# Regrouping of the chunk stages in the RWKV core into two full PSUM banks plus one sampled chunk

A Trainium2 kernel in raw Bass, reviewed for correctness before it was run.

## The reference

~~~python
import jax, jax.numpy as jnp
from jax import lax
import numpy as np
D_MODEL = 1024
BATCH = 1
SEQ = 1024
DEPTH = 2
DEC_BATCH = 8
DEC_SEQ = 8
PAST_LEN = 1024
PAGE_SIZE = 128
N_MIXERS = 2
N_A = (DEPTH + 1) // 2
N_B = DEPTH // 2
RW_HEAD = 64
RW_HEADS = D_MODEL // RW_HEAD
RW_DECAY_LORA = 64
RW_AAA_LORA = 64
RW_GATE_LORA = 160
RW_GN_EPS = 64e-5
ATT_GROUPS = ((128, 1), (512, 4), (2048, 16))
N_GROUPS = 3
ATT_HEADS = 8
ATT_HEAD_DIM = 64
ATT_WIDTH = ATT_HEADS * ATT_HEAD_DIM
ATT_SCALE = ATT_HEAD_DIM ** -0.5
ROT_DIM = ATT_HEAD_DIM // 4
ROPE_THETA = 500000.0
D_FF = 2816
CONV_W = 3
NORM_EPS = 1e-6
F32 = jnp.float32
kernel_name = 'hybrid_rwkv7_dilated_swa_convffn_step'
def rmsnorm(x, g):
    xf = x.astype(F32)
    y = xf * lax.rsqrt(jnp.mean(xf * xf, axis=-1, keepdims=True) + NORM_EPS)
    return (y * g.astype(F32)).astype(x.dtype)
def rope(x, pos):
    half = ROT_DIM // 2
    inv = jnp.power(ROPE_THETA, -jnp.arange(half, dtype=F32) / half)
    ang = pos.astype(F32)[:, None] * inv[None, :]
    cos = jnp.cos(ang)[None, :, None, :]
    sin = jnp.sin(ang)[None, :, None, :]
    xf = x.astype(F32)
    x1, x2 = xf[..., :half], xf[..., half:ROT_DIM]
    out = jnp.concatenate([x1 * cos - x2 * sin, x2 * cos + x1 * sin, xf[..., ROT_DIM:]], axis=-1)
    return out.astype(x.dtype)
def rwkv7_mix(xn, shift_prev, s0, p):
    (mu, wr, wk, wv, wo, w0, w1, w2, a0, a1, a2, g1, g2, k_k, k_a, r_k, lnx_g, lnx_b) = p
    b, t, d = xn.shape
    h, n = RW_HEADS, RW_HEAD
    prev = jnp.concatenate([shift_prev[:, None, :].astype(xn.dtype), xn[:, :-1]], axis=1)
    xx = prev - xn
    xr, xw, xk, xv, xa, xg = [xn + xx * mu[i] for i in range(6)]
    r = xr @ wr
    k = xk @ wk
    v = xv @ wv
    w = -jax.nn.softplus(-(w0 + jnp.tanh(xw @ w1) @ w2)) - 0.5
    a = jax.nn.sigmoid(a0 + (xa @ a1) @ a2)
    g = jax.nn.sigmoid(xg @ g1) @ g2
    heads = lambda z: z.reshape(b, t, h, n).astype(F32)
    kk = heads(k * k_k)
    kk = kk / jnp.maximum(jnp.linalg.norm(kk, axis=-1, keepdims=True), 1e-12)
    k = k * (1 + (a - 1) * k_a)
    r_h, k_h, v_h, a_h = heads(r), heads(k), heads(v), heads(a)
    decay = jnp.exp(-jnp.exp(heads(w)))
    def step(S, inp):
        r_t, d_t, k_t, v_t, kk_t, a_t = inp
        sk = jnp.einsum('bhvk,bhk->bhv', S, kk_t)
        S = (S * d_t[:, :, None, :] - sk[..., None] * (kk_t * a_t)[:, :, None, :]
             + v_t[..., None] * k_t[:, :, None, :])
        return S, jnp.einsum('bhvk,bhk->bhv', S, r_t)
    tm = lambda z: jnp.swapaxes(z, 0, 1)
    s_fin, ys = lax.scan(step, s0.astype(F32),
                         (tm(r_h), tm(decay), tm(k_h), tm(v_h), tm(kk), tm(a_h)))
    y = tm(ys)
    mean = jnp.mean(y, axis=-1, keepdims=True)
    var = jnp.mean(jnp.square(y - mean), axis=-1, keepdims=True)
    y = ((y - mean) * lax.rsqrt(var + RW_GN_EPS)).reshape(b, t, d) * lnx_g + lnx_b
    bonus = jnp.sum(r_h * k_h * r_k, axis=-1, keepdims=True) * v_h
    y = (y + bonus.reshape(b, t, d)).astype(xn.dtype)
    out = (y * g) @ wo
    return out, xn[:, -1], s_fin.astype(s0.dtype)
def dilated_group_prompt(q, k, v, window, dil):
    b, s, h, e = q.shape
    blk = window // dil
    n_sub = s // dil
    nb = -(-n_sub // blk)
    lp = nb * blk
    def sub(z):
        z = z.reshape(b, n_sub, dil, h, e).transpose(0, 2, 1, 3, 4)
        return jnp.pad(z, ((0, 0), (0, 0), (0, lp - n_sub), (0, 0), (0, 0)))
    def band(z):
        z = jnp.pad(sub(z), ((0, 0), (0, 0), (blk, 0), (0, 0), (0, 0))).reshape(b, dil, nb + 1, blk, h, e)
        return jnp.concatenate([z[:, :, :-1], z[:, :, 1:]], axis=3)
    qb = sub(q).reshape(b, dil, nb, blk, h, e)
    kb, vb = band(k), band(v)
    sc = jnp.einsum('bdnqhe,bdnkhe->bdnqhk', qb, kb, preferred_element_type=F32) * ATT_SCALE
    qi = jnp.arange(blk)[:, None]
    kj = jnp.arange(2 * blk)[None, :]
    dist = qi + blk - kj
    kidx = jnp.arange(nb)[:, None, None] * blk + kj[None] - blk
    valid = (dist >= 0)[None] & (dist <= blk)[None] & (kidx >= 0)
    sc = jnp.where(valid[None, None, :, :, None, :], sc, -jnp.inf)
    lse = jax.nn.logsumexp(sc, axis=-1)
    pr = jnp.exp(sc - lse[..., None])
    o = jnp.einsum('bdnqhk,bdnkhe->bdnqhe', pr, vb.astype(F32))
    o = o.reshape(b, dil, lp, h, e)[:, :, :n_sub].transpose(0, 2, 1, 3, 4).reshape(b, s, h, e)
    lse = lse.reshape(b, dil, lp, h)[:, :, :n_sub].transpose(0, 2, 1, 3).reshape(b, s, h)
    return o, lse
def dilated_group_sample(q, k_all, v_all, window, dil, offset):
    t = q.shape[1]
    nk = window // dil + 1
    idx = offset + jnp.arange(t)[:, None] - dil * jnp.arange(nk)[None, :]
    valid = idx >= 0
    idx = jnp.maximum(idx, 0)
    kg = jnp.take(k_all, idx, axis=1)
    vg = jnp.take(v_all, idx, axis=1)
    sc = jnp.einsum('bthe,btjhe->bthj', q, kg, preferred_element_type=F32) * ATT_SCALE
    sc = jnp.where(valid[None, :, None, :], sc, -jnp.inf)
    lse = jax.nn.logsumexp(sc, axis=-1)
    pr = jnp.exp(sc - lse[..., None])
    o = jnp.einsum('bthj,btjhe->bthe', pr, vg.astype(F32))
    return o, lse
def dilated_attention(xn, pos, bufs, wqkv, wo):
    b, t, _ = xn.shape
    qkv = (xn @ wqkv).reshape(b, t, 3, N_GROUPS, ATT_HEADS, ATT_HEAD_DIM)
    outs, lses, new = [], [], []
    for gi in range(N_GROUPS):
        window, dil = ATT_GROUPS[gi]
        q = rope(qkv[:, :, 0, gi], pos)
        k = rope(qkv[:, :, 1, gi], pos)
        v = qkv[:, :, 2, gi]
        if bufs is None:
            o, lse = dilated_group_prompt(q, k, v, window, dil)
            keep = min(window, t)
            new.append(jnp.stack([k[:, t - keep:], v[:, t - keep:]], axis=2))
        else:
            buf = bufs[gi].astype(k.dtype)
            k_all = jnp.concatenate([buf[:, :, 0], k], axis=1)
            v_all = jnp.concatenate([buf[:, :, 1], v], axis=1)
            o, lse = dilated_group_sample(q, k_all, v_all, window, dil, buf.shape[1])
            new.append(jnp.stack([k, v], axis=2))
        outs.append(o)
        lses.append(lse)
    wts = jax.nn.softmax(jnp.stack(lses), axis=0)
    o = jnp.sum(wts[..., None] * jnp.stack(outs), axis=0)
    y = o.reshape(b, t, ATT_WIDTH).astype(xn.dtype) @ wo
    return y, new
def conv_ffn(xn, prev, wup, cw, cb, wdown):
    t = xn.shape[1]
    hid = xn @ wup
    hp = jnp.concatenate([prev.astype(hid.dtype), hid], axis=1)
    c = cb
    for j in range(CONV_W):
        c = c + hp[:, j:j + t] * cw[j]
    gate, val = jnp.split(c, 2, axis=-1)
    out = (jax.nn.gelu(gate, approximate=True) * val) @ wdown
    return out, hp[:, t:]
def run_trunk(x, pos, shift0, wkv0, kv_bufs, conv0, norm_g, rw, at_wqkv, at_wo, ff):
    new_shift, new_wkv, new_conv = [], [], []
    new_kv = [[], [], []]
    ia = 0
    ib = 0
    for layer in range(DEPTH):
        g = norm_g[layer]
        hn = rmsnorm(x, g[0])
        if layer % N_MIXERS == 0:
            mo, sh, st = rwkv7_mix(hn, shift0[ia], wkv0[ia], [p[ia] for p in rw])
            new_shift.append(sh)
            new_wkv.append(st)
            ia += 1
        else:
            bufs = None if kv_bufs is None else [buf[ib] for buf in kv_bufs]
            mo, kvs = dilated_attention(hn, pos, bufs, at_wqkv[ib], at_wo[ib])
            for gi in range(N_GROUPS):
                new_kv[gi].append(kvs[gi])
            ib += 1
        x = x + rmsnorm(mo, g[1])
        hn = rmsnorm(x, g[2])
        fo, cs = conv_ffn(hn, conv0[layer], ff[0][layer], ff[1][layer], ff[2][layer], ff[3][layer])
        new_conv.append(cs)
        x = x + rmsnorm(fo, g[3])
    kv_out = [jnp.stack(kv) for kv in new_kv]
    return x, jnp.stack(new_shift), jnp.stack(new_wkv), kv_out, jnp.stack(new_conv)
def setup_inputs(seed: int = 0) -> dict:
    key = jax.random.key(seed)
    ks = iter(jax.random.split(key, 64))
    nrm = lambda shape, scale=1.0: jax.random.normal(next(ks), shape, F32) * scale
    D = D_MODEL
    H, N = RW_HEADS, RW_HEAD
    F2 = 2 * D_FF
    wl = [min(w, PAST_LEN) for (w, _) in ATT_GROUPS]
    kvshape = lambda L: (N_B, DEC_BATCH, L, 2, ATT_HEADS, ATT_HEAD_DIM)
    return {
        'x_prompt': nrm((BATCH, SEQ, D)),
        'x_sample': nrm((DEC_BATCH, DEC_SEQ, D)),
        'state_shift': nrm((N_A, DEC_BATCH, D)),
        'state_wkv': nrm((N_A, DEC_BATCH, H, N, N), 0.3),
        'cache_kv_w128': nrm(kvshape(wl[0])),
        'cache_kv_w512': nrm(kvshape(wl[1])),
        'cache_kv_w2048': nrm(kvshape(wl[2])),
        'state_conv': nrm((DEPTH, DEC_BATCH, CONV_W - 1, F2)),
        'norm_g': 1.0 + nrm((DEPTH, 4, D), 0.05),
        'rw_mu': jax.random.uniform(next(ks), (N_A, 6, D), F32),
        'rw_wr': nrm((N_A, D, D), D ** -0.5),
        'rw_wk': nrm((N_A, D, D), D ** -0.5),
        'rw_wv': nrm((N_A, D, D), D ** -0.5),
        'rw_wo': nrm((N_A, D, D), D ** -0.5),
        'rw_w0': nrm((N_A, D), 0.5),
        'rw_w1': nrm((N_A, D, RW_DECAY_LORA), D ** -0.5),
        'rw_w2': nrm((N_A, RW_DECAY_LORA, D), 0.3 * RW_DECAY_LORA ** -0.5),
        'rw_a0': nrm((N_A, D), 0.5),
        'rw_a1': nrm((N_A, D, RW_AAA_LORA), D ** -0.5),
        'rw_a2': nrm((N_A, RW_AAA_LORA, D), 0.3 * RW_AAA_LORA ** -0.5),
        'rw_g1': nrm((N_A, D, RW_GATE_LORA), D ** -0.5),
        'rw_g2': nrm((N_A, RW_GATE_LORA, D), RW_GATE_LORA ** -0.5),
        'rw_kk': 0.85 + nrm((N_A, D), 0.05),
        'rw_ka': 1.0 + nrm((N_A, D), 0.05),
        'rw_rk': nrm((N_A, H, N), 0.1),
        'rw_lnx_g': 1.0 + nrm((N_A, D), 0.05),
        'rw_lnx_b': nrm((N_A, D), 0.02),
        'at_wqkv': nrm((N_B, D, 3 * N_GROUPS * ATT_WIDTH), D ** -0.5),
        'at_wo': nrm((N_B, ATT_WIDTH, D), ATT_WIDTH ** -0.5),
        'ff_wup': nrm((DEPTH, D, F2), D ** -0.5),
        'ff_conv_w': nrm((DEPTH, CONV_W, F2), CONV_W ** -0.5),
        'ff_conv_b': nrm((DEPTH, F2), 0.02),
        'ff_wdown': nrm((DEPTH, D_FF, D), D_FF ** -0.5),
    }
def reference(x_prompt, x_sample, state_shift, state_wkv, cache_kv_w128, cache_kv_w512,
              cache_kv_w2048, state_conv, norm_g, rw_mu, rw_wr, rw_wk, rw_wv, rw_wo,
              rw_w0, rw_w1, rw_w2, rw_a0, rw_a1, rw_a2, rw_g1, rw_g2, rw_kk, rw_ka, rw_rk,
              rw_lnx_g, rw_lnx_b, at_wqkv, at_wo, ff_wup, ff_conv_w, ff_conv_b, ff_wdown):
    rw = (rw_mu, rw_wr, rw_wk, rw_wv, rw_wo, rw_w0, rw_w1, rw_w2, rw_a0, rw_a1, rw_a2,
          rw_g1, rw_g2, rw_kk, rw_ka, rw_rk, rw_lnx_g, rw_lnx_b)
    ff = (ff_wup, ff_conv_w, ff_conv_b, ff_wdown)
    dt = x_prompt.dtype
    bp, tp = x_prompt.shape[0], x_prompt.shape[1]
    ts = x_sample.shape[1]
    pos_p = jnp.arange(tp, dtype=jnp.int32)
    y_prompt, p_shift, p_wkv, p_kv, p_conv = run_trunk(
        x_prompt, pos_p,
        jnp.zeros((N_A, bp, D_MODEL), dt),
        jnp.zeros((N_A, bp, RW_HEADS, RW_HEAD, RW_HEAD), dt),
        None,
        jnp.zeros((DEPTH, bp, CONV_W - 1, 2 * D_FF), dt),
        norm_g, rw, at_wqkv, at_wo, ff)
    pos_s = PAST_LEN + jnp.arange(ts, dtype=jnp.int32)
    y_sample, s_shift, s_wkv, s_kv, s_conv = run_trunk(
        x_sample, pos_s, state_shift, state_wkv,
        (cache_kv_w128, cache_kv_w512, cache_kv_w2048), state_conv,
        norm_g, rw, at_wqkv, at_wo, ff)
    return (y_prompt, y_sample, p_shift, p_wkv, p_kv[0], p_kv[1], p_kv[2], p_conv,
            s_shift, s_wkv, s_kv[0], s_kv[1], s_kv[2], s_conv)
_drawn_inputs = setup_inputs
def setup_inputs(seed=0):
    import zlib
    import numpy as np
    out = dict(_drawn_inputs(seed))
    spreads = {}
    factors = {}
    for name, (base, spread) in spreads.items():
        noise = np.random.default_rng([zlib.crc32(name.encode()), seed]).standard_normal(out[name].shape)
        drawn = base * np.exp(spread * noise) if base else spread * noise
        out[name] = __import__('jax').numpy.asarray(drawn.astype(out[name].dtype))
    for name, factor in factors.items():
        out[name] = (out[name] * factor).astype(out[name].dtype)
    return out
~~~

## The kernel before

This version passed the check below.

Parts that the change does not touch are left out, as marked.

~~~python
from contextlib import ExitStack
import numpy as np
import concourse.bass as bass
from concourse import mybir
F32 = mybir.dt.float32
ACT = mybir.ActivationFunctionType
ALU = mybir.AluOpType
AX = mybir.AxisListType
D, SEQ, NB, NS = 1024, 1024, 8, 8
P = 128
KT = D // P
T = SEQ + NB * NS
DFF = 2816
FT = DFF // P
PAIRS, HD, C = D // 128, 64, 64
NCH = T // C
GROUPS3 = ((128, 1), (512, 4), (2048, 16))
AP_ = 4
EPS, GN_EPS = 1e-6, 64e-5
DEC = float(np.exp(-0.5))
SCALE = HD ** -0.5
NEG = -1e30
TB = [(0, 384), (384, 384), (768, 320)]
class Machine:
    def __init__(self, nc, ctx):
        self.nc = nc
        sb = lambda n, w: ctx.enter_context(nc.sbuf_tensor("sb_" + n, [P, w], F32))
# ... lines 28 to 36 left out
        self.ps = ctx.enter_context(nc.psum_tensor("ps", [P, 8, 512], F32))
        self.norm_sems = [ctx.enter_context(nc.semaphore(f"norm_{n}")) for n in (
# ... lines 39 to 42 left out
def tiles(region, start, count, width):
    return region[:, start:start + count * width].rearrange("p (n w) -> p n w", w=width)
def load_constants(m, a):
    nc = m.nc
    with ExitStack() as ctx:
        loaded = ctx.enter_context(nc.semaphore("const_loaded"))
# ... lines 49 to 109 left out
def ffn(m, a, layer):
    nc = m.nc
    PADW = SEQ + 2 + NB * (NS + 2)
    with ExitStack() as ctx:
        sem = lambda n: ctx.enter_context(nc.semaphore(f"ff{layer}_{n}"))
# ... lines 115 to 188 left out
        def _(act):
# ... lines 190 to 194 left out
            with act.Fori(0, FT // 2) as i:
                for s in range(2):
                    act.wait_ge(wload[s], i * 48 + 48)
                    act.wait_ge(conv, i * 4 + 2 * s + 1)
                    for q in range(2):
# ... lines 200 to 202 left out
                        for b, (t0, n) in enumerate(TB):
                            act.wait_ge(up, i * 12 + 6 * s + 3 * q + b + 1)
                            src = m.ps[:, 3 * q + b, 0:n]
                            if b < 2:
                                act.activation(row[:, 2 + t0:2 + t0 + n], src, ACT.Copy).then_inc(padded, 1)
                            else:
                                act.activation(row[:, 2 + t0:2 + SEQ], src[:, 0:SEQ - t0], ACT.Copy)
                                act.activation(pview(row)[:, :, 2:2 + NS],
# ... lines 211 to 250 left out
def dense(m, name, w, kt, rhs, out):
    nc = m.nc
    with ExitStack() as ctx:
        sem = lambda n: ctx.enter_context(nc.semaphore(f"{name}_{n}"))
# ... lines 255 to 288 left out
def store_y(m, a):
    nc = m.nc
    with ExitStack() as ctx:
        stored = ctx.enter_context(nc.semaphore("y_stored"))
# ... lines 293 to 297 left out
def rwkv_inputs(m, a, scratch):
    nc = m.nc
    L1 = 64 + 64 + 160
    MIXES = (("w", 1), ("a", 4), ("g", 5), ("r", 0), ("k", 2), ("v", 3))
    NU = 3 * PAIRS
    with ExitStack() as ctx:
        sem = lambda n: ctx.enter_context(nc.semaphore(f"in_{n}"))
# ... lines 305 to 357 left out
                for k in range(KT):
                    if j >= 2:
                        dve.wait_ge(product, (3, 6, 12, 12 + 24, 12 + 48)[j - 2])
                    dve.scalar_tensor_tensor(out=mix[j % 2][:, k, :], in0=xx[:, k, :], scalar=mu[:, row, k:k + 1],
                                             in1=m.H[:, k, :], op0=ALU.mult, op1=ALU.add).then_inc(mixed, 1)
        @block.tensor
        def _(pe):
            u = 0
            for j, cols in enumerate(((0, 64), (64, 128), (128, 256), (256, 288))):
                src = (0, 1, 0, 0)[j]
                lo = 64 if j == 1 else 0
                if j == 0:
                    pe.wait_ge(params, 48)
                for b, (t0, n) in enumerate(TB):
                    if j >= 2:
                        pe.wait_ge(copied, 3 * (j - 2) + b + 1)
                    for k in range(KT):
                        if b == 0 and j < 3:
                            pe.wait_ge(mixed, 8 * j + k + 1)
                        mm = pe.matmul(m.ps[lo:lo + cols[1] - cols[0], 3 * (j % 2) + b, 0:n],
                                       l1[:, k, cols[0]:cols[1]], mix[src][:, k, t0:t0 + n],
                                       start=(k == 0), stop=(k == KT - 1))
                    mm.then_inc(product, 1)
            for j in range(3):
                with pe.Fori(0, PAIRS // 2) as i:
                    for s in range(2):
                        pe.wait_ge(wload[s], i * 16 + (16 + 64 * j))
                        pe.wait_ge(mixed, 32 + 8 * j)
                        for b, (t0, n) in enumerate(TB):
                            pe.wait_ge(copied, i * 6 + (24 * j + 3 * s + 6 + b + 1))
                            for k in range(KT):
                                mm = pe.matmul(m.ps[:, 3 * s + b, 0:n], wt[s][:, k, :],
                                               mix[(j + 1) % 2][:, k, t0:t0 + n],
                                               start=(k == 0), stop=(k == KT - 1))
                            mm.then_inc(product, 1)
        @block.scalar
        def _(act):
            for j, (tile, lo, rows, func) in enumerate(((0, 0, 64, ACT.Tanh), (0, 64, 64, ACT.Copy),
                                                        (1, 0, 128, ACT.Sigmoid), (2, 0, 32, ACT.Sigmoid))):
                for b, (t0, n) in enumerate(TB):
                    act.wait_ge(product, 3 * j + b + 1)
                    act.activation(lora[lo:lo + rows, tile, t0:t0 + n], m.ps[lo:lo + rows, 3 * (j % 2) + b, 0:n],
                                   func).then_inc(copied, 1)
            with act.Fori(0, NU // 2) as i:
                for s in range(2):
                    for b, (t0, n) in enumerate(TB):
                        act.wait_ge(product, i * 6 + (12 + 3 * s + b + 1))
                        act.activation(stage[:, s, t0:t0 + n], m.ps[:, 3 * s + b, 0:n], ACT.Copy).then_inc(copied, 1)
def rwkv_core(m, a, scratch):
    nc = m.nc
    G3 = [(0, 6), (6, 12), (12, NCH)]
    PC = NCH - 1
    SC = NCH - 1
    with ExitStack() as ctx:
        sem = lambda n: ctx.enter_context(nc.semaphore(f"rw_{n}"))
        consts, zeroed, loaded, prep_d, prep_a, bdin, copies, full, outd, outa, am, stp, std, masked, out_s, done = (
            sem(n) for n in ("consts", "zeroed", "loaded", "prep_d", "prep_a", "bdin", "copies", "psum_full", "dve_out",
                             "act_out", "level_mask", "state_psum", "state", "batch_masked",
                             "state_out", "pair_done"))
        row = lambda reg, n: reg[:, n * T:(n + 1) * T]
        ch = lambda t: t.rearrange("p (c s) -> p c s", s=C)
        V, G, RKR, Rt, Qt, Kk = (row(m.big, 10 + n) for n in range(6))
        SG, A, LS = (row(m.big, 19 + n) for n in range(3))
        EP, EI, Xs, Ts = (row(m.w, n) for n in range(4))
        lora = tiles(m.big, 16 * T, 3, T)
        offs = {"tmp": 0}
        def small(w):
            o = offs["tmp"]
            offs["tmp"] += w
            assert offs["tmp"] <= 5216
            return m.tmp[:, o:o + w]
        reset = small(T)
        lm = small(6 * C).rearrange("p (l j) -> p l j", l=6)
        ms = small(4 * C).rearrange("p (l j) -> p l j", l=4)
        two, bones = small(C), small(P)
        zeros, mean64 = m.w[:, 5 * T:5 * T + HD], m.w[:, 5 * T + HD:5 * T + HD + P]
        rowb = small(NB)
        lw2 = small(4 * P).rearrange("p (n j) -> p n j", n=4)
        pv = small(8)
        pend = small(PC + NB)
        qm = small(NB * (C + NS))
        sout = small(9 * HD).rearrange("p (n v) -> p n v", n=9)
        sbc = small(NB * HD).rearrange("p (b v) -> p b v", b=NB)
        Bc, Kc, Yc, ATc, KQc, Hc, Ec, BTc = (ch(row(m.x, n)) for n in range(8))
        KTc, VTc, QTc, BVc, Sc, Uc, AMc, RBc, RKc, Nc = (ch(row(m.big, n)) for n in range(10))
        Xc, Tc, Vc, Wc, Gc = ch(Xs), ch(Ts), ch(V), ch(LS), ch(Xs)
        YT, YC, SQ2, RS2, BB = EI, Xs, EP, A, Ts
        um, vm = Kk[:, 0:NB * HD].rearrange("p (b v) -> p b v", b=NB), SG[:, 0:NB * HD].rearrange("p (b v) -> p b v", b=NB)
        Qch, Rch = ch(Qt), ch(Rt)
        PW0, PA0, PKK, PKA, PRK, PLG, PLB = range(7)
        col = lambda j: pv[:, j:j + 1]
        bc = lambda ap, n: ap.unsqueeze(1).broadcast_to([ap.shape[0], n, ap.shape[1]])
        halves = ((0, 64), (64, 128))
        heads = (slice(0, 64), slice(64, 128))
        def bank(st, g, lo=0, hi=P, c0=0, c1=None):
            n = G3[g][1] - G3[g][0] if c1 is None else c1
            return m.ps[lo:hi, 3 * (st % 2) + g, c0 * C:n * C].rearrange("p (c s) -> p c s", s=C)
        TAKER = {"sig": "a", "a": "a", "g": "a", "kn": "d", "at": "d", "kq": "d", "rb": "d", "rk": "d", "bt": "a",
                 "kt": "a", "vt": "a", "qt": "a", "bv": "a", "t0": "d"}
        for l in range(1, 6):
            TAKER[f"t{l}"] = "d"
# ... lines 459 to 462 left out
        ORDER = list(TAKER)
        NST = len(ORDER)
# ... lines 465 to 467 left out
        def taken(st, g):
            who = TAKER[st]
            return 3 * sum(TAKER[x] == who for x in ORDER[:idx[st]]) + g + 1
        def wait_full(eng, i, st, g):
            eng.wait_ge(full, i * (3 * NST) + (3 * idx[st] + g + 1))
        def wait_taken(eng, i, st, g):
            sem, count = (outd, i * nd + taken(st, g)) if TAKER[st] == "d" else (outa, i * na + taken(st, g))
            eng.wait_ge(sem, count)
        block = ctx.enter_context(nc.Block())
# ... lines 477 to 494 left out
        def _(pool):
# ... lines 496 to 499 left out
            for i in range(PAIRS):
                for l in range(6):
                    for g, (c0, c1) in enumerate(G3):
                        if l == 0:
                            wait_taken(pool, i, "at", g)
                            wait_full(pool, i, "bt", g)
                        else:
                            wait_full(pool, i, f"t{l - 1}", g)
                            if l == 1:
# ... lines 509 to 512 left out
                wait_full(pool, i, "Y", 2)
                pool.tensor_tensor(um, bc(Uc[:, SC, :], NB), rowb.unsqueeze(2).broadcast_to([P, NB, HD]), ALU.mult)
                pool.tensor_tensor(vm, bc(VTc[:, SC, :], NB), rowb.unsqueeze(2).broadcast_to([P, NB, HD]),
                                   ALU.mult).then_inc(masked, 1)
        @block.scalar
        def _(act):
            for i in range(PAIRS):
                act.wait_ge(loaded, i * 96 + 96)
                for st, dst, func, bias in (("sig", SG, ACT.Sigmoid, PW0), ("a", A, ACT.Sigmoid, PA0), ("g", G, ACT.Copy, None)):
                    for g, (t0, n) in enumerate(TB):
                        wait_full(act, i, st, g)
                        src = m.ps[:, 3 * (idx[st] % 2) + g, 0:n]
                        if bias is None:
                            act.activation(dst[:, t0:t0 + n], src, func).then_inc(outa, 1)
                        else:
                            act.activation(dst[:, t0:t0 + n], src, func, bias=col(bias)).then_inc(outa, 1)
                act.wait_ge(prep_d, i * 7 + 1)
# ... lines 530 to 536 left out
                act.drain()
                act.activation(pend[:, 0:PC], EP[:, C - 1:SEQ:C], ACT.Copy)
                act.activation(pend[:, PC:PC + NB], EP[:, SEQ + NS - 1:T:NS], ACT.Copy).then_inc(prep_a, 1)
                act.wait_ge(prep_d, i * 7 + 7)
                dst = qm.rearrange("p (b x) -> p b x", x=C + NS)[:, :, 0:NS]
                act.activation(dst, Qt[:, SEQ:T].rearrange("p (b s) -> p b s", b=NB), ACT.Copy).then_inc(copies, 1)
                def out(st, dst, scale=1.0):
                    for g, (c0, c1) in enumerate(G3):
                        wait_full(act, i, st, g)
                        act.activation(dst[:, c0:c1, :], bank(idx[st], g), ACT.Copy, scale=scale).then_inc(outa, 1)
# ... lines 547 to 549 left out
                out("qt", QTc)
                out("bv", BVc)
                out("G", Gc, scale=-1.0)
                out("U", Uc, scale=-1.0)
                for g, (t0, n) in enumerate(TB):
                    wait_full(act, i, "Y", g)
                    act.activation(YT[:, t0:t0 + n], m.ps[:, 3 * (idx["Y"] % 2) + g, 0:n], ACT.Copy).then_inc(outa, 1)
                wait_taken(act, i, "mean", 2)
                act.activation(SQ2, YC, ACT.Square).then_inc(prep_a, 1)
                for g, (t0, n) in enumerate(TB):
                    wait_full(act, i, "var", g)
                    act.activation(RS2[:, t0:t0 + n], m.ps[:, 3 * (idx["var"] % 2) + g, 0:n], ACT.Sqrt,
                                   bias=m.eps[:, 1:2]).then_inc(outa, 1)
        @block.vector
        def _(dve):
            dve.nop().then_inc(done, 1)
            dve.wait_ge(zeroed, 1)
            dve.wait_ge(consts, 8 * 16)
            for i in range(PAIRS):
                dve.wait_ge(loaded, i * 96 + 96)
                dve.tensor_scalar(Qt, Kk, col(PKK), None, ALU.mult).then_inc(prep_d, 1)
                wait_taken(dve, i, "sig", 2)
                dve.tensor_tensor_scan(LS, reset, SG, 0.0, ALU.mult, ALU.add)
                dve.drain()
                dve.tensor_tensor(SG, LS, SG, ALU.subtract).then_inc(prep_d, 1)
                wait_taken(dve, i, "a", 2)
                dve.tensor_scalar(Ts, A, -1.0, col(PKA), ALU.add, ALU.mult)
                dve.drain()
                dve.scalar_tensor_tensor(out=Kk, in0=Ts, scalar=1.0, in1=Kk, op0=ALU.add, op1=ALU.mult)
                dve.drain()
                dve.scalar_tensor_tensor(out=RKR, in0=Rt, scalar=col(PRK), in1=Kk, op0=ALU.mult,
                                         op1=ALU.mult).then_inc(prep_d, 1)
                for g, (t0, n) in enumerate(TB):
                    wait_full(dve, i, "kn", g)
                    dve.tensor_scalar(EI[:, t0:t0 + n], m.ps[:, 3 * (idx["kn"] % 2) + g, 0:n], 1e-24, None,
                                      ALU.max).then_inc(outd, 1)
                dve.wait_ge(prep_a, i * 7 + 2)
                dve.reciprocal(Xs, EI)
                dve.drain()
                dve.tensor_tensor(Qt, Qt, Xs, ALU.mult).then_inc(prep_d, 1)
                dve.wait_ge(prep_d, i * 7 + 4)
                dve.tensor_tensor(A, A, Qt, ALU.mult).then_inc(prep_d, 1)
                dve.wait_ge(prep_a, i * 7 + 6)
                dve.wait_ge(prep_d, i * 7 + 5)
                dve.tensor_tensor(Rt, Rt, EP, ALU.mult).then_inc(prep_d, 1)
                dve.tensor_tensor(Qt, Qt, SG, ALU.mult).then_inc(prep_d, 1)
                dve.tensor_tensor(Bc, ch(A), ch(EI), ALU.mult)
                dve.tensor_tensor(Kc, ch(Kk), ch(EI), ALU.mult).then_inc(bdin, 1)
                def split(g):
                    c0, c1 = G3[g]
                    return [(c0, c1, 0)] if g < 2 else [(c0, PC, 0), (SC, SC + 1, 1)]
                for st, which, dst in (("at", 0, ATc), ("kq", 0, KQc), ("rb", 1, RBc), ("rk", 1, RKc)):
                    for g, (c0, c1) in enumerate(G3):
                        wait_full(dve, i, st, g)
                        for s0, s1, sampled in split(g):
                            mask = ms[:, which + 2 * sampled, :]
                            ins = dve.tensor_tensor(dst[:, s0:s1, :], bank(idx[st], g, 0, P, s0 - c0, s1 - c0),
                                                    bc(mask, s1 - s0), ALU.mult)
                        ins.then_inc(outd, 1)
                for g, (c0, c1) in enumerate(G3):
                    dve.wait_ge(am, i * 18 + g + 1)
                    dve.tensor_tensor(Yc[:, c0:c1, :], bc(two, c1 - c0), AMc[:, c0:c1, :], ALU.subtract)
                    wait_full(dve, i, "t0", g)
                    dve.tensor_tensor(Xc[:, c0:c1, :], bc(two, c1 - c0), bank(idx["t0"], g), ALU.subtract).then_inc(outd, 1)
                for l in range(1, 6):
                    for g, (c0, c1) in enumerate(G3):
                        wait_full(dve, i, f"t{l}", g)
                        dve.tensor_copy(Tc[:, c0:c1, :], bank(idx[f"t{l}"], g)).then_inc(outd, 1)
                    for st, dst in ((f"x{l}", Xc), (f"y{l}", Yc)):
                        if st in idx:
                            for g, (c0, c1) in enumerate(G3):
                                wait_full(dve, i, st, g)
                                dve.tensor_tensor(dst[:, c0:c1, :], dst[:, c0:c1, :], bank(idx[st], g),
                                                  ALU.subtract).then_inc(outd, 1)
                for g, (c0, c1) in enumerate(G3):
                    wait_full(dve, i, "H", g)
                    dve.tensor_copy(Hc[:, c0:c1, :], bank(idx["H"], g)).then_inc(outd, 1)
                for g, (c0, c1) in enumerate(G3):
                    wait_full(dve, i, "E", g)
                    dve.tensor_tensor(Ec[:, c0:c1, :], bc(two, c1 - c0), bank(idx["E"], g), ALU.subtract).then_inc(outd, 1)
                for g, (c0, c1) in enumerate(G3):
                    c1 = min(c1, PC)
                    wait_full(dve, i, "N", g)
                    dve.tensor_tensor(Nc[:, c0:c1, :], bank(idx["N"], g, 0, P, 0, c1 - c0),
                                      pend[:, c0:c1].unsqueeze(2).broadcast_to([P, c1 - c0, HD]), ALU.mult).then_inc(outd, 1)
                wait_taken(dve, i, "N", 2)
                dve.tensor_copy(Sc[:, 0, :], Nc[:, 0, :]).then_inc(std, 1)
                for c in range(1, PC):
                    dve.wait_ge(stp, i * 16 + c)
                    dst = Sc[:, c, :] if c < PC - 1 else sout[:, 8, :]
                    dve.scalar_tensor_tensor(out=dst, in0=m.ps[:, 6 + c % 2, 0:HD], scalar=pend[:, c:c + 1],
                                             in1=Nc[:, c, :], op0=ALU.mult, op1=ALU.add).then_inc(std, 1)
                for g, (c0, c1) in enumerate(G3):
                    wait_full(dve, i, "W", g)
                    dve.tensor_tensor(Wc[:, c0:c1, :], BVc[:, c0:c1, :], bank(idx["W"], g), ALU.add).then_inc(outd, 1)
                for g, (t0, n) in enumerate(TB):
                    wait_full(dve, i, "mean", g)
                    dve.tensor_tensor(YC[:, t0:t0 + n], YT[:, t0:t0 + n], m.ps[:, 3 * (idx["mean"] % 2) + g, 0:n],
                                      ALU.subtract).then_inc(outd, 1)
                dve.wait_ge(stp, i * 16 + 16)
                dve.tensor_tensor(sout[:, 0:NB, :], m.ps[:, 6, :].rearrange("p (b v) -> p b v", b=NB), sbc, ALU.add)
                dve.drain()
                dve.tensor_tensor(sout[:, 0:NB, :], sout[:, 0:NB, :],
                                  pend[:, PC:PC + NB].unsqueeze(2).broadcast_to([P, NB, HD]), ALU.mult).then_inc(std, 1)
                wait_taken(dve, i, "var", 2)
                dve.reciprocal(SQ2, RS2)
                dve.drain()
                dve.scalar_tensor_tensor(out=YC, in0=YC, scalar=col(PLG), in1=SQ2, op0=ALU.mult, op1=ALU.mult)
                for g, (t0, n) in enumerate(TB):
                    wait_full(dve, i, "bonus", g)
                    dve.tensor_tensor(BB[:, t0:t0 + n], V[:, t0:t0 + n], m.ps[:, 3 * (idx["bonus"] % 2) + g, 0:n],
                                      ALU.mult).then_inc(outd, 1)
                wait_taken(dve, i, "bonus", 2)
                dve.wait_ge(out_s, i * 16 + 16)
                dve.scalar_tensor_tensor(out=YC, in0=YC, scalar=col(PLB), in1=BB, op0=ALU.add, op1=ALU.add)
                dve.drain()
                dve.tensor_tensor(m.H[:, bass.ds(i, 1), :].rearrange("p a t -> p (a t)"), YC, G, ALU.mult).then_inc(done, 1)
        @block.tensor
        def _(pe):
            pe.wait_ge(zeroed, 1)
            pe.wait_ge(consts, 8 * 16)
            for i in range(PAIRS):
                def free(st, g):
                    if idx[st] >= 2:
                        wait_taken(pe, i, ORDER[idx[st] - 2], g)
                def blocks(st, parts):
                    for g, (t0, n) in enumerate(TB):
                        free(st, g)
                        for q, (lhs, rhs) in enumerate(parts):
                            mm = pe.matmul(m.ps[:, 3 * (idx[st] % 2) + g, 0:n], lhs, rhs[:, t0:t0 + n],
                                           start=(q == 0), stop=(q == len(parts) - 1))
                        mm.then_inc(full, 1)
                def chunks(st, parts, before=None, last=NCH):
                    for g, (c0, c1) in enumerate(G3):
                        free(st, g)
                        if before is not None:
                            before(g)
                        for c in range(c0, min(c1, last)):
                            for q, (lhs, rhs) in enumerate(parts):
                                for r in heads:
                                    mm = pe.matmul(m.ps[r, 3 * (idx[st] % 2) + g, (c - c0) * C:(c - c0 + 1) * C], lhs[r, c, :],
                                                   rhs[r, c, :] if len(rhs.shape) == 3 else rhs[r],
                                                   start=(q == 0), stop=(q == len(parts) - 1))
                        mm.then_inc(full, 1)
# ... lines 694 to 710 left out
                for l in range(1, 6):
                    def ready_t(g):
                        pe.wait_ge(am, i * 18 + 3 * l + g + 1)
                        wait_taken(pe, i, f"x{l - 1}" if l > 1 else "t0", g)
                    chunks(f"t{l}", [(AMc, Xc)], ready_t)
                    def ready_x(g):
# ... lines 717 to 724 left out
                wait_taken(pe, i, "E", 2)
                for c in range(1, PC):
                    pe.wait_ge(std, i * 17 + c)
                    for r in heads:
                        mm = pe.matmul(m.ps[r, 6 + c % 2, 0:HD], Ec[r, c, :], Sc[r, c - 1, :], start=True, stop=True)
                    mm.then_inc(stp, 1)
                pe.wait_ge(std, i * 17 + PC)
                pe.wait_ge(copies, i * 1 + 1)
                for g, (c0, c1) in enumerate(G3):
                    free("W", g)
                    for c in range(c0, c1):
                        for r in heads:
                            dst = m.ps[r, 3 * (idx["W"] % 2) + g, (c - c0) * C:(c - c0 + 1) * C]
                            if c == 0:
                                mm = pe.matmul(dst, Qch[r, 0, :], zeros[r], start=True, stop=True)
                            elif c < PC:
                                mm = pe.matmul(dst, Qch[r, c, :], Sc[r, c - 1, :], start=True, stop=True)
                            else:
                                for b in range(NB):
                                    mm = pe.matmul(dst, qm[r, b * C:(b + 1) * C], sbc[r, b, :], start=(b == 0), stop=(b == NB - 1))
                    mm.then_inc(full, 1)
                chunks("U", [(Yc, Wc)], lambda g: wait_taken(pe, i, "W", g))
                for g, (c0, c1) in enumerate(G3):
                    free("Y", g)
                    wait_taken(pe, i, "U", g)
                    for c in range(c0, c1):
                        sampled = c == SC
                        if sampled:
                            for r in heads:
# ... lines 754 to 757 left out
                        for q, (lhs, rhs) in enumerate(((Sc, Rch), (Uc, RBc), (VTc, RKc))):
                            if q == 0 and (sampled or c == 0):
                                continue
                            for r in heads:
                                mm = pe.matmul(m.ps[r, 3 * (idx["Y"] % 2) + g, (c - c0) * C:(c - c0 + 1) * C],
                                               lhs[r, c - 1 if q == 0 else c, :], rhs[r, c, :],
                                               start=(q == (c == 0)) and not sampled, stop=(q == 2), skip_group_check=sampled)
                    mm.then_inc(full, 1)
# ... lines 766 to 770 left out
                for q, (lhs, rhs) in enumerate(((BTc, um), (KTc, vm))):
                    for r in heads:
                        mm = pe.matmul(m.ps[r, 6, :], lhs[r, SC, :], rhs[r].rearrange("p b v -> p (b v)"), start=(q == 0), stop=(q == 1))
                mm.then_inc(stp, 1)
                pe.wait_ge(prep_a, i * 7 + 7)
                blocks("var", [(mean64, SQ2)])
                blocks("bonus", [(bones, RKR)])
AO_TILE = 13
def prompt_attention(m, a, scratch):
    nc = m.nc
    with ExitStack() as ctx:
        sem = lambda n: ctx.enter_context(nc.semaphore(f"pa_{n}"))
# ... lines 783 to 789 left out
        Q, K, V, R = bt(0), bt(1), bt(2), bt(3)
        NMZ = [tiles(m.big, (4 + 3 * g) * T, 3, T) for g in range(3)]
        AO = tiles(m.big, AO_TILE * T, AP_, T)
        Vt = m.big[:, 17 * T:17 * T + 8 * P].rearrange("p (n j) -> p n j", n=8)
        COS, SIN = bt(18), bt(19)
        SM = [m.big[:, (20 * T + s * 1024):(20 * T + s * 1024 + 512)].rearrange("p (h k) -> p h k", h=2) for s in range(2)]
        PT = [m.big[:, (20 * T + s * 1024 + 512):(20 * T + s * 1024 + 1024)].rearrange("p (h k q) -> p h k q", h=2, k=2)
# ... lines 797 to 803 left out
        def tok(ap, g, i):
            if g == 0:
                return ap[..., i * P:(i + 1) * P]
            if g == 1:
                lead = "p" if len(ap.shape) == 2 else "p c"
                return ap[..., 0:SEQ].rearrange(f"{lead} (n j r) -> {lead} n r j", n=2, r=4)[..., i // 4, i % 4, :]
            lead = "p" if len(ap.shape) == 2 else "p c"
            return ap[..., 0:SEQ].rearrange(f"{lead} (j r) -> {lead} r j", r=16)[..., 2 * i:2 * i + 2, :]
        def stationary(ap, g, i):
            if g < 2:
                return [(slice(0, P), tok(ap, g, i))]
            one = ap[:, 0:SEQ].rearrange("p (j r) -> p r j", r=16)
            return [(slice(64 * r, 64 * r + 64), one[:, 2 * i + r, :]) for r in range(2)]
        def before(g, i):
            return (i - 1 if g == 0 and i else i - 4 if g == 1 and i >= 4 else None)
        block = ctx.enter_context(nc.Block())
        @block.sync
# ... lines 821 to 839 left out
        def _(pe):
            pe.sem_inc(proj, 45)
            pe.wait_ge(consts, 64)
            with pe.Fori(0, AP_) as i:
                for g in range(3):
# ... lines 845 to 857 left out
                    if g:
                        pe.wait_ge(pt, i * 24 + 8 * g)
                    else:
                        pe.wait_ge(merged, i * 1 + 1)
                    product(0, 0, Q)
# ... lines 863 to 869 left out
                    for i8 in range(8):
                        for rows, lhs in stationary(V, g, i8):
                            dst = m.ps[rows, 6 + i8 // 4, (i8 % 4) * P:(i8 % 4 + 1) * P]
                            if g < 2:
                                mm = pe.transpose(dst, lhs, m.ident[:, :])
                            else:
                                mm = pe.matmul(dst, lhs, m.ident[:, :], start=True, stop=True)
                        if i8 % 4 == 3:
# ... lines 878 to 880 left out
                    def scores(n):
                        if n >= 2:
                            pe.wait_ge(biased, i * 24 + 8 * g + n - 1)
                        for h in range(2):
                            r = slice(64 * h, 64 * h + 64)
                            for q, kt in ((0, before(g, n)), (1, n)):
                                if kt is None:
                                    continue
                                lhs = tok(Q[r], g, n) if g < 2 else R[r, n * P:(n + 1) * P]
                                mm = pe.matmul(m.ps[:, 2 * (n % 2) + h, q * P:(q + 1) * P], lhs, tok(K[r], g, kt),
                                               start=True, stop=True)
# ... lines 892 to 927 left out
        def _(act):
            with act.Fori(0, AP_) as i:
                for g in range(3):
# ... lines 931 to 938 left out
                    def exps(n):
                        act.wait_ge(maxed, i * 24 + 8 * g + n + 1)
                        lo = 0 if before(g, n) is not None else P
                        for h in range(2):
                            ins = act.activation(SM[n % 2][:, h, lo:2 * P], SM[n % 2][:, h, lo:2 * P], ACT.Exp,
                                                 bias=nm[:, n, h:h + 1], accum_out=zz[:, n, h:h + 1])
                        ins.then_inc(expd, 1)
                    def take(n):
# ... lines 947 to 949 left out
                        ps = m.ps[:, 4 + n % 2, :].rearrange("p (h k q) -> p h k q", h=2, k=2)
                        lo = 0 if before(g, n) is not None else 1
                        act.activation(PT[n % 2][:, :, lo:2, :], ps[:, :, lo:2, :], ACT.Copy).then_inc(pt, 1)
                    for n in range(9):
# ... lines 954 to 962 left out
        def _(dve):
            dve.wait_ge(consts, 64)
            dve.nop().then_inc(merged, 1)
            with dve.Fori(0, AP_) as i:
                for g in range(3):
# ... lines 968 to 980 left out
                    for n in range(10):
                        if n < 8:
                            b4 = before(g, n)
                            lo, k0 = (0, 0) if b4 is not None else (P, 1)
                            dve.wait_ge(sfull, i * 24 + 8 * g + n + 1)
                            if n >= 2:
                                dve.wait_ge(ptfull, i * 24 + 8 * g + n - 1)
                            src = m.ps[:, 2 * (n % 2):2 * (n % 2) + 2, lo:2 * P]
                            mk = masks[:, k0:2, :].rearrange("p n k -> p (n k)") if g < 2 else masks[:, 2, :]
                            dve.scalar_tensor_tensor(out=SM[n % 2][:, :, lo:2 * P], in0=src, scalar=SCALE,
                                                     in1=mk.unsqueeze(1).broadcast_to([P, 2, 2 * P - lo]),
# ... lines 992 to 1002 left out
                N, M, Z = ([NMZ[g][:, c, 0:SEQ] for g in range(3)] for c in range(3))
                low = R[:, 0:SEQ]
                dve.drain()
                dve.tensor_tensor(low, M[0], M[1], ALU.min)
                dve.drain()
                dve.tensor_tensor(low, low, M[2], ALU.min)
                dve.drain()
                for g in range(3):
# ... lines 1011 to 1026 left out
def sampled_attention(m, a, scratch):
    nc = m.nc
    NK, CW = 9, (320, 512, 512)
    ROUNDS = NB // 2
    with ExitStack() as ctx:
        sem = lambda n: ctx.enter_context(nc.semaphore(f"sa_{n}"))
# ... lines 1033 to 1037 left out
        AO = tiles(m.big, AO_TILE * T, AP_, T)
# ... lines 1039 to 1067 left out
        def _(pe):
# ... lines 1069 to 1076 left out
            with pe.Fori(0, ROUNDS) as i:
# ... lines 1078 to 1094 left out
                for n, (c0, w) in enumerate(cols):
                    mm = pe.transpose(m.ps[0:w, 3 + n // 4, (n % 4) * P:(n % 4 + 1) * P] if n < 8 else
                                      m.ps[0:w, 5, (n - 8) * P:(n - 7) * P], ss[:, c0:c0 + w], m.ident[:, :])
                    if n in (3, 7, 11):
                        mm.then_inc(ptfull, 1)
                for b in range(2):
                    pe.wait_ge(vin[b], i * 16 + 16)
                    for c in range(AP_):
                        for n in range(12):
                            if n < NK:
                                lhs, rhs = vv[b][:, n, c * P:(c + 1) * P], ptb[:, n, 64 * b + 16 * c:64 * b + 16 * c + 16]
                            else:
                                lhs, rhs = vs[0:64, n - NK, c * P:(c + 1) * P], ptb[0:64, n, 64 * b + 16 * c:64 * b + 16 * c + 16]
                            if b == 0 and c == 0 and n in (0, 4, 8):
                                pe.wait_ge(pt, i * 4 + (n // 4 + 1 if n < 8 else 4))
                            mm = pe.matmul(m.ps[:, 7, (4 * b + c) * 16:(4 * b + c + 1) * 16], lhs, rhs, start=(n == 0), stop=(n == 11))
                mm.then_inc(ofull, 1)
# ... lines 1112 to 1158 left out
def hybrid_step(nc, a):
    rkv = nc.dram_tensor("rkv_scratch", [3 * PAIRS, P, T], F32, kind="Internal").ap()
    qkv = nc.dram_tensor("qkv_scratch", [3, 3 * AP_, P, NB * NS], F32, kind="Internal").ap()
# ... lines 1162 to 1182 left out
def _tiled(w):
    k, n = w.shape
    return np.ascontiguousarray(w.reshape(k // P, P, n // P, P).transpose(2, 1, 0, 3))
def _channels(x):
    t, c = x.shape
    return np.ascontiguousarray(x.T.reshape(c // P, P, t).transpose(1, 0, 2))
def _constants():
    f = np.float32
# ... lines 1191 to 1210 left out
    c["c_reset"] = np.tile(r, (P, 1))
# ... lines 1212 to 1219 left out
    pos = np.concatenate([np.arange(SEQ), np.tile(SEQ + np.arange(NS), NB)]).astype(f)
# ... lines 1221 to 1243 left out
    c["c_smask"] = sm
    return c
def _by_channel(v):
    return np.ascontiguousarray(np.moveaxis(v.reshape(*v.shape[:-1], -1, P), -1, 0).reshape(P, -1))
def _rwkv_arrays(inp):
    r = {}
# ... lines 1250 to 1272 left out
    r["s0bd"] = bd.reshape(PAIRS, P, NB, P)
    return r
def _attention_arrays(inp):
    r = {}
# ... lines 1277 to 1285 left out
    r["vc"] = np.ascontiguousarray(kv[:, :, 1].reshape(NB, nk // P, P, AP_ * P).transpose(0, 2, 1, 3))
    return r
def _ffn_arrays(inp):
    r = {}
# ... lines 1290 to 1297 left out
    r["ffv"] = vec
    return r
_OUTS = {"o_y": (P, KT, T), "o_shift": (P, KT, 1 + NB), "o_state": (PAIRS, P, 9, HD),
         "o_k": (3 * AP_, P, T), "o_v": (3 * AP_, P, T), "o_conv": (2, 2 * FT, P, 2 + 2 * NB)}
def kernel(**inputs):
# ... lines 1303 to 1309 left out
    aps = {n: nc.dram_tensor(n, list(v.shape), F32, kind="ExternalInput").ap() for n, v in arrays.items()}
    aps |= {n: nc.dram_tensor(n, list(s), F32, kind="ExternalOutput").ap() for n, s in _OUTS.items()}
# ... lines 1312 to 1318 left out
    c = np.ascontiguousarray
    p_kv = [c(kv[g][SEQ - min(w, SEQ):SEQ])[None, None] for g, (w, _d) in enumerate(GROUPS3)]
    s_kv = [c(kv[g][SEQ:]).reshape(1, NB, NS, 2, 2 * AP_, HD) for g in range(3)]
    return (c(y[0:SEQ])[None], c(y[SEQ:]).reshape(NB, NS, D), c(sh[0])[None, None], c(st[8])[None, None], *p_kv,
            c(conv[:, :, 0:2].transpose(0, 2, 1))[:, None], c(sh[1:])[None], c(st[0:8])[None], *s_kv,
            c(conv[:, :, 2:].reshape(2, 2 * DFF, NB, 2).transpose(0, 2, 3, 1)))
~~~

## The change

The 17 chunks of 64 tokens in `rwkv_core` are regrouped from 6, 6 and 5 per PSUM bank to 8, 8 and 1. Two banks are then filled to 512 fp32 columns with prompt chunks, and the third holds only the sampled chunk. Group and mask now coincide, so `split` returns a single range and the third group needs one DVE instruction per masked stage instead of two. The clamp on `N` goes as well, because the last group is now the sampled chunk alone.

~~~diff
--- before.py
+++ after.py
@@ -404,9 +404,9 @@
                         act.wait_ge(product, i * 6 + (12 + 3 * s + b + 1))
                         act.activation(stage[:, s, t0:t0 + n], m.ps[:, 3 * s + b, 0:n], ACT.Copy).then_inc(copied, 1)
 def rwkv_core(m, a, scratch):
     nc = m.nc
-    G3 = [(0, 6), (6, 12), (12, NCH)]
+    G3 = [(0, 8), (8, 16), (16, NCH)]
     PC = NCH - 1
     SC = NCH - 1
     with ExitStack() as ctx:
         sem = lambda n: ctx.enter_context(nc.semaphore(f"rw_{n}"))
@@ -596,9 +596,9 @@
                 dve.tensor_tensor(Bc, ch(A), ch(EI), ALU.mult)
                 dve.tensor_tensor(Kc, ch(Kk), ch(EI), ALU.mult).then_inc(bdin, 1)
                 def split(g):
                     c0, c1 = G3[g]
-                    return [(c0, c1, 0)] if g < 2 else [(c0, PC, 0), (SC, SC + 1, 1)]
+                    return [(c0, c1, int(g == 2))]
                 for st, which, dst in (("at", 0, ATc), ("kq", 0, KQc), ("rb", 1, RBc), ("rk", 1, RKc)):
                     for g, (c0, c1) in enumerate(G3):
                         wait_full(dve, i, st, g)
                         for s0, s1, sampled in split(g):
@@ -627,9 +627,8 @@
                 for g, (c0, c1) in enumerate(G3):
                     wait_full(dve, i, "E", g)
                     dve.tensor_tensor(Ec[:, c0:c1, :], bc(two, c1 - c0), bank(idx["E"], g), ALU.subtract).then_inc(outd, 1)
                 for g, (c0, c1) in enumerate(G3):
-                    c1 = min(c1, PC)
                     wait_full(dve, i, "N", g)
                     dve.tensor_tensor(Nc[:, c0:c1, :], bank(idx["N"], g, 0, P, 0, c1 - c0),
                                       pend[:, c0:c1].unsqueeze(2).broadcast_to([P, c1 - c0, HD]), ALU.mult).then_inc(outd, 1)
                 wait_taken(dve, i, "N", 2)
~~~

## The check

The check is the build for the chip, then a run in the instruction-level simulator with its race detector on. The run must end, and the outputs must be finite and agree with the reference within bounds. The ways it can end:

A. it passes
B. a data race: two accesses to the same memory (SBUF, PSUM or DRAM) that nothing orders, a PSUM bank conflict among them
C. a semaphore race: a wait that different increments can meet, or an increment or clear that is not ordered with a wait and can change what the wait sees
D. deadlock or hang: instructions wait on each other for ever, whether the build finds the cycle, the simulator stops, or the run times out
E. NaN or inf turns up in an output or on the way
F. wrong values: finite, but they differ from the reference by more than the check allows
G. a read of memory that was never written or still holds another tile's data, or an access out of bounds
H. the build refuses the kernel: no space, an operand or instruction that the hardware rules do not allow, or a check of the builder such as low-precision accumulation
I. the chip stops the program with an error

## The review, before the run

**Bank capacity.** Eight chunks of 64 fp32 are 512 columns, exactly one 2 KiB bank. `bank()` with n = 8 addresses `0:512`, which is in bounds. The state chain keeps banks 6 and 7, and the stages keep `3 * (st % 2) + g`, banks 0 to 5. Safe.

**Bank reuse.** `free(st, g)` waits until group g of the stage two earlier is taken. That is a per-bank rule, so it holds even where one stage is cut by `TB` and the next by `G3`. No bank conflict found.

**Masks.** Groups 0 and 1 now cover chunks 0–15, all prompt. Group 2 is chunk 16, all sampled. `int(g == 2)` selects the right `ms` row. Safe.

**Stages written and drained by `G3`.** `at` to `rk`, the transposes through `out`, the `t/x/y` levels, `H`, `E`, `W`, `U` and the pool's level masks all iterate over `G3` on both sides. Safe.

**Stages written and drained by `TB`.** `sig`, `a`, `g`, `kn`, `var` and `bonus` use `blocks`, `mean` has its own loop over `TB`, and their drains enumerate `TB`. Safe.

**The stage that crosses: `Y`.** PE writes it by `G3`: `for g, (c0, c1) in enumerate(G3)` with destination columns `(c - c0) * C`. ACT drains it by `TB`: `act.activation(YT[:, t0:t0 + n], m.ps[:, 3 * (idx["Y"] % 2) + g, 0:n], ACT.Copy)`.

Before the change the two cuts were the same: 6·64 = 384, 12·64 = 768, and 5·64 = 320. Now they differ.
- Bank 0 holds tokens 0–511. ACT copies columns 0–383 to `YT` 0–383. Tokens 384–511 are dropped.
- Bank 1 holds tokens 512–1023. ACT copies its first 384 columns, tokens 512–895, to `YT` 384–767.
- Bank 2 holds tokens 1024–1087 in columns 0–63. ACT copies 320 columns to `YT` 768–1087. The sampled tokens land at 768–831, and positions 832–1087 receive leftovers of earlier stages.

The leftovers are finite, since `rwkv_inputs` and the early `TB` stages already wrote columns 0–319 of bank 2. So this is neither an unwritten read nor a NaN. The `full` and `outa` counts still agree at three per stage, and `wait_full(act, i, "Y", g)` orders the read after the bank's writes. The race detector has nothing to report.

The misplaced rows go through group norm, are combined with a correctly placed bonus and gate, and enter `m.H`. From token 384 on, `y_prompt` is wrong, and all of `y_sample` is wrong. Layer 1's K/V and conv outputs follow. The shift and wkv state outputs do not come from `YT`.

**`N`.** DVE now also computes `Nc[:, 16, :]` with `pend[:, 16:17]`. `pend` has 24 columns, and `Nc[:, 16]` is never read: the chain uses chunks 0–15. This is harmless in value.

On the PE side, `chunks` has `last=NCH`, and the call for `N` is not shown. If it passes `last=PC`, `range(16, 16)` is empty. Then `mm.then_inc(full, 1)` lands a second time on group 1's last matmul. If both increments are kept, `full` still reaches its count, and DVE reads an old chunk of group 2's bank that nobody uses. If the builder refuses a second update, the build fails. If it drops one, DVE waits for ever. This is the main rival outcome.

**State chain, `W` and sampled accumulation.** `Sc[c - 1]` is used only for c ≤ 15. The `qm`/`sbc` products now start at column 0 of their own bank. The Trainium skill's PSUM page says a start clears the bank's bits on the 32-partition quadrants it writes, but not its data, and no other chunk of that stage shares the bank. Safe.

**Least trust.** The `Y` drain by `TB`.

A 2%, B 4%, C 1%, D 5%, E 2%, F 66%, G 3%, H 16%, I 1%.

Forecast: F.

## The result

The version gave wrong values.

~~~text
output 0 (1, 1024, 1024): relative error 8.916e-01 (under 2e-2 is asked for); farthest at (0, 1020, 304): 7.014986515045166 for -5.84246826171875
output 1 (8, 8, 1024): relative error 1.035e+00 (under 2e-2 is asked for); farthest at (1, 6, 1020): 4.203413486480713 for -6.356135845184326
output 2 (1, 1, 1024): relative error 5.344e-08 (under 2e-2 is asked for); farthest at (0, 0, 120): 2.064974308013916 for 2.064974069595337
output 3 (1, 1, 16, 64, 64): relative error 7.381e-06 (under 2e-2 is asked for); farthest at (0, 0, 11, 9, 47): 3.432382583618164 for 3.4324400424957275
output 4 (1, 1, 128, 2, 8, 64): relative error 1.059e+00 (under 2e-2 is asked for); farthest at (0, 0, 107, 1, 4, 47): 1.533562421798706 for -3.1452271938323975
output 5 (1, 1, 512, 2, 8, 64): relative error 1.061e+00 (under 2e-2 is asked for); farthest at (0, 0, 73, 1, 6, 48): -2.304047107696533 for 2.815237045288086
output 6 (1, 1, 1024, 2, 8, 64): relative error 8.374e-01 (under 2e-2 is asked for); farthest at (0, 0, 525, 1, 4, 63): -1.7687408924102783 for 3.5322980880737305
output 7 (2, 1, 2, 5632): relative error 1.070e+00 (under 2e-2 is asked for); farthest at (1, 0, 0, 2945): -3.282198905944824 for 1.306930661201477
output 8 (1, 8, 1024): relative error 3.613e-06 (under 2e-2 is asked for); farthest at (0, 6, 506): -3.1287331581115723 for -3.128753900527954
output 9 (1, 8, 16, 64, 64): relative error 9.561e-06 (under 2e-2 is asked for); farthest at (0, 4, 12, 35, 53): 3.9517290592193604 for 3.9518089294433594
output 10 (1, 8, 8, 2, 8, 64): relative error 1.025e+00 (under 2e-2 is asked for); farthest at (0, 0, 3, 0, 0, 31): -3.0897421836853027 for 1.4512033462524414
output 11 (1, 8, 8, 2, 8, 64): relative error 1.029e+00 (under 2e-2 is asked for); farthest at (0, 2, 1, 1, 6, 44): 3.05716609954834 for -1.6482131481170654
output 12 (1, 8, 8, 2, 8, 64): relative error 1.023e+00 (under 2e-2 is asked for); farthest at (0, 3, 5, 0, 3, 28): 3.397245407104492 for -1.2484378814697266
output 13 (2, 8, 2, 5632): relative error 1.014e+00 (under 2e-2 is asked for); farthest at (0, 2, 0, 1883): 0.5190753936767578 for -3.896317720413208
~~~

## The repair

A later version passed the same check. Against the failing version:

~~~diff
--- before.py
+++ after.py
@@ -545,19 +545,20 @@
                         wait_full(act, i, st, g)
                         act.activation(dst[:, c0:c1, :], bank(idx[st], g), ACT.Copy, scale=scale).then_inc(outa, 1)
                 out("bt", BTc)
                 out("kt", KTc)
                 out("vt", VTc)
                 out("qt", QTc)
                 out("bv", BVc)
                 out("G", Gc, scale=-1.0)
                 out("U", Uc, scale=-1.0)
-                for g, (t0, n) in enumerate(TB):
+                for g, (c0, c1) in enumerate(G3):
+                    t0, n = c0 * C, (c1 - c0) * C
                     wait_full(act, i, "Y", g)
                     act.activation(YT[:, t0:t0 + n], m.ps[:, 3 * (idx["Y"] % 2) + g, 0:n], ACT.Copy).then_inc(outa, 1)
                 wait_taken(act, i, "mean", 2)
                 act.activation(SQ2, YC, ACT.Square).then_inc(prep_a, 1)
                 for g, (t0, n) in enumerate(TB):
                     wait_full(act, i, "var", g)
                     act.activation(RS2[:, t0:t0 + n], m.ps[:, 3 * (idx["var"] % 2) + g, 0:n], ACT.Sqrt,
                                    bias=m.eps[:, 1:2]).then_inc(outa, 1)
         @block.vector
~~~

## Why

The fault is a mismatch between two cuts of the same 1088 tokens. PE writes stage `Y` by `G3`, at columns `(c - c0) * C` of bank `3 * (idx["Y"] % 2) + g`. ACT empties it by `TB`, which the change left at `[(0, 384), (384, 384), (768, 320)]`:

`for g, (t0, n) in enumerate(TB):`
`act.activation(YT[:, t0:t0 + n], m.ps[:, 3 * (idx["Y"] % 2) + g, 0:n], ACT.Copy).then_inc(outa, 1)`

With the old groups of 6, 6 and 5 chunks the two cuts coincided (384, 384 and 320 tokens). With `G3 = [(0, 8), (8, 16), (16, NCH)]` the banks hold tokens 0–511, 512–1023 and 1024–1087. In every pair, ACT then does the following:

- Group 0 copies columns 0–383, so `YT` 0–383 is right and tokens 384–511 are lost.
- Group 1 copies columns 0–383 to `YT` 384–767, so tokens 512–895 sit 128 places too early and tokens 896–1023 are lost.
- Group 2 copies columns 0–319 to `YT` 768–1087. The 64 sampled tokens land at 768–831, and 832–1087 get columns 64–319, which `Y` did not write.

Those leftover columns are finite. `rwkv_inputs` and the stages cut by `TB` wrote columns 0–319 of that bank earlier, so no NaN or unwritten read appears. Each group still raises `full` and `outa` once, and each copy still waits for its bank. No semaphore or race check objects.

The outputs fit. Outputs 2, 3, 8 and 9 (shift and wkv state) do not pass through `YT`, and their errors are below 1e-5. Every other output does, and each is wrong by 0.8 to 1.1. The worst elements reported for the prompt all lie at token 384 or later: 1020 in output 0, 896 + 107 = 1003 in output 4, 512 + 73 = 585 in output 5, and 525 in output 6.

The sizes agree too. Output 5 covers tokens 512–1023 and shows 1.061, while output 6 covers all 1024 tokens and shows 0.8374. If the measure is a ratio of norms and tokens 0–383 are right, the second should be near 1.06 · sqrt(640/1024) = 0.838. The formula of the measure is not shown, so this is support and not proof.

The repair changes one loop header and adds one line:

`for g, (c0, c1) in enumerate(G3):`
`t0, n = c0 * C, (c1 - c0) * C`

The copies become (0, 512), (512, 512) and (1024, 64), which are the ranges PE wrote. This cures the fault at its source. The `wait_full` and `act.activation` lines are untouched, as are the `out(...)` calls around them.

The other stages drained by `TB` are also written by `TB` where their PE calls are printed (`var` and `bonus`); the passing run speaks for the rest. `mean` is subtracted by `TB` from a `YT` filled by `G3`. Any order this needs held, since the repaired version passed with the race detector on.

The new `G3`, the one-range `split` and the removed clamp on `N` all remain in the version that passed, so none is a fault once the drain of `Y` follows `G3`. How the matmuls of `N` treat group 2 is in lines left out. The passing run shows that it neither stops the build, hangs nor spoils a checked output.

## On a chip

Yes, a chip would misplace the same tokens and give wrong outputs, because the copy reads wrong columns whatever the timing; this rests on the code. The Trainium skill's PSUM page ("PSUM — Partial Sum Buffer") says that bytes a matmul does not write keep their old data and stay readable by ScalarE, so the leftovers would be taken there too, without an error.

## The review in hindsight

The review was right on both letter and place. What decided it was sorting the stages by how they are written and how they are drained, which left one that crosses: "PE writes it by `G3`" and "ACT drains it by `TB`". It then worked out the ranges, and it said that the shift and wkv state outputs do not come from `YT`; they came out correct.

Two small flaws are worth naming. Its list of lost tokens names 384–511 but not 896–1023, which sit in columns 384–511 of bank 1. "Layer 1's K/V and conv outputs follow" can be read as sparing layer 0's conv state; the worst element of output 13 is at layer index 0, because layer 0's FFN already takes its input from the spoiled mix.

The 16% on a builder refusal came from the `N` stage, whose call is left out, and it was marked as a rival.

## What to carry to other kernels

When a table of group bounds changes, list every loop that writes or reads a buffer filled by those groups, and check that writer and reader of each stage put a given token at the same bank and column. Two tables that happen to describe the same cut hide such a crossing until one of them moves; here 6·64, 6·64 and 5·64 equalled the lengths in `TB`. Matching semaphore counts say nothing about matching columns, and here the old PSUM data read by mistake was finite, so only the comparison with the reference caught this fault.
